# A change to a kernel

A Trainium2 kernel in raw Bass. Each change is traced through the code before it is run; then its result is given, and at the end why.

## The inputs

From the reference program:

~~~python
D_MODEL = 1024
BATCH = 1
SEQ = 256
DEPTH = 2
D_MIX = D_MODEL
SSD_INNER = D_MIX // 2
SSD_HEAD_DIM = 64
SSD_HEADS = SSD_INNER // SSD_HEAD_DIM
SSD_GROUPS = 2
SSD_STATE = 128
SSD_CONV = 4
SSD_CHUNK = 128
SSD_XBC = SSD_INNER + 2 * SSD_GROUPS * SSD_STATE
POOL_WIDTH = D_MIX // 4
POOL_GROUPS = 4
POOL_GROUP_DIM = POOL_WIDTH // POOL_GROUPS
ATTN_WIDTH = D_MIX - SSD_INNER - POOL_WIDTH
ATTN_HEAD_DIM = 64
ATTN_HEADS = ATTN_WIDTH // ATTN_HEAD_DIM
ROPE_DIM = ATTN_HEAD_DIM // 4
ROPE_THETA = 500000.0
MOBA_BLOCK = 256
MOBA_TOPK = 3
MOBA_QCHUNK = 64
D_FF = 2816
RMS_EPS = 1e-6
OFF_Z = 0
OFF_XBC = OFF_Z + SSD_INNER
OFF_DT = OFF_XBC + SSD_XBC
OFF_POOL = OFF_DT + SSD_HEADS
OFF_Q = OFF_POOL + POOL_WIDTH
OFF_K = OFF_Q + ATTN_WIDTH
OFF_V = OFF_K + ATTN_WIDTH
IN_COLS = OFF_V + ATTN_WIDTH
GRID_W = 64
CTX_LEN = 256
HEAD_DIM = 64
N_HEADS_A = 8
N_KV_A = 2
N_HEADS_B = 8
N_KV_B = 2
G_A = N_HEADS_A // N_KV_A
G_B = N_HEADS_B // N_KV_B
QA = N_HEADS_A * HEAD_DIM
def setup_inputs(seed=0):
    out = dict(first_inputs(seed))
    for name, value in second_inputs(seed + 1).items():
        if name != "x":
            out[name + "_2"] = value
    return out
def setup_inputs(seed=0):
    import zlib
    import numpy as np
    out = dict(_drawn_inputs(seed))
    spreads = {}
    factors = {'conv_b': 4.274,
     'ctx_2': 6.201,
     'ada_b_2': 4.182,
     'norm1_g_2': 3.318,
     'norm2_g_2': 3.616,
     'qnorm_a_2': 8.0,
     'knorm_a_2': 8.0,
     'qnorm_b_2': 8.0,
     'knorm_b_2': 8.0,
     'sink_b_2': 8.0}
    for name, (base, spread) in spreads.items():
        noise = np.random.default_rng([zlib.crc32(name.encode()), seed]).standard_normal(out[name].shape)
        drawn = base * np.exp(spread * noise) if base else spread * noise
        out[name] = jnp.asarray(drawn.astype(out[name].dtype))
    for name, factor in factors.items():
        out[name] = (out[name] * factor).astype(out[name].dtype)
    return out
~~~

## The kernel

This version passes the check below. Parts that the changes do not touch are left out, as marked.

~~~python
from contextlib import ExitStack, contextmanager
import numpy as np
import concourse.bass as bass
from concourse import mybir
F32 = mybir.dt.float32
F32R = mybir.dt.float32r
ACT = mybir.ActivationFunctionType
ALU = mybir.AluOpType
AX = mybir.AxisListType.X
P = 128
S = 256
NT = S // P
D = 1024
KD = D // P
DEPTH = 2
# ... lines 16 to 18 left out
FC = 256
FB = FC // P
N1 = F1 // FC
NX = FE // FC
NM = NE * NX
GC = 512
PIECE = 2048
# ... lines 26 to 32 left out
TALL = NE - len(CAPS)
MID = TALL - 1
NWIDE = MID
SLOTS = sum(CAPS)
OFFS = tuple(sum(CAPS[:i]) for i in range(len(CAPS)))
LAST = NE - 1
# ... lines 39 to 109 left out
    def loop(self, engine, label, turns, start=0):
        before = dict(self.count)
# ... lines 112 to 119 left out
def moe_order():
    kinds = "MM" + "NM" * 11 + "M" + "NNN" + "N" + "NNNW" * 13 + "NNW" + "LLW" + "LW" * 11 + "LWW"
    of = {"W": iter([(r, j) for r in range(NWIDE) for j in range(NX)]), "M": iter([(MID, j) for j in range(NX)]),
# ... lines 123 to 140 left out
HOME = [n % 3 if n < FIRST else (n - FIRST + 3) % RAWS for n in range(len(PIECES))]
# ... lines 142 to 147 left out
def build(nc, T, out, mods, kept):
    ctx = ExitStack()
    with ctx:
# ... lines 151 to 158 left out
        sem = Sems()
# ... lines 160 to 162 left out
        x_hi, x_lo = sb("x_hi", [P, KD, S], F32R), sb("x_lo", [P, KD, S], F32R)
        ht_hi, ht_lo = sb("ht_hi", [P, FB, S], F32R), sb("ht_lo", [P, FB, S], F32R)
        res = sb("res", [P, NT, D])
        xn = sb("xn", [P, NT, D])
        gbc = sb("gbc", [P, D])
        gcol = sb("gcol", [P, 4, KD])
        sg = sb("sg", [P, NT, FC])
        hb = sb("hb", [P, NT, FC])
        st = sb("st", [P, 2, NT])
        ident = sb("ident", [P, P])
# ... lines 173 to 178 left out
        mod = sb("mod", [P, KD, S])
# ... lines 180 to 185 left out
        def over(name, at, shape, dt=F32):
            size = 4 * int(np.prod(shape[1:]))
            assert shared_at + at + size <= shared_end, (name, at, size)
            return nc.alloc_sbuf_tensor_at(name, shape, dt, offset=shared_at + at)
# ... lines 190 to 195 left out
        e_hi = over("e_hi", e_at, [P, PIECE], F32R)
        e_lo = over("e_lo", e_at + 4 * PIECE, [P, PIECE], F32R)
        route_at = 4 * (ARENA + KD * S + 2 * P + 3 * P + 2 * S)
        assert e_at + 8 * PIECE <= route_at
        route = over("route", route_at, [P, 1344])
# ... lines 201 to 206 stand in the diff
            n = int(np.prod(shape))
            assert at + n <= ARENA, (at, n)
            ap = arena[:, at:at + n]
# ... lines 210 to 277 left out
        before, count_to = rpart(0, P), rpart(P, P)
# ... lines 279 to 294 left out
        BH = P // 2
# ... lines 296 to 324 left out
        def _(sp):
# ... lines 326 to 343 left out
            def ffn(label, wg, wu, wd, after, ada=None, loaded=False):
                if not loaded:
                    gate_up(wg, wu, 0)
                    gate_up(wg, wu, FC)
                if ada is None:
                    with seen.loop(sp, label, N1 - 2) as i:
                        gate_up(wg, wu, i * FC + 2 * FC)
                        down(wd, i * FC)
                else:
                    sp.wait_ge(sem["res_ready"], seen("res_ready", ada[2] * NT))
                    sp.sem_inc(sem["past_wait"], 1)
                    with seen.loop(sp, label, 4) as i:
                        for q in range(2):
                            sp.wait_ge(sem[f"ada_acc{q}"], seen(f"ada_acc{q}"))
                            sp.sem_inc(sem["past_wait"], 1)
                            sp.dma_start(adaw[:, q], kview(ada[0])[:, :, bass.ds(i * 2 * AC + (ada[1] * 8 + q) * AC, AC)]
                                         ).then_inc(sem[f"ada_in{q}"], 16)
                            gate_up(wg, wu, i * 2 * FC + (2 + q) * FC)
                            down(wd, i * 2 * FC + q * FC)
                    gate_up(wg, wu, (N1 - 1) * FC)
                    down(wd, (N1 - 3) * FC)
                for n in (N1 - 2, N1 - 1):
                    after[n - N1 + 2]()
                    down(wd, n * FC)
            def layer(l):
                W = {k: T[k][l] for k in ("ff1_w_gate", "ff1_w_up", "ff1_w_down", "w_in", "w_out",
                                          "ff2_w_gate", "ff2_w_up", "ff2_w_down")}
                ffn("sp_ff1", W["ff1_w_gate"], W["ff1_w_up"], W["ff1_w_down"],
                    [lambda: plain(W["w_in"], *IN_UNITS[0]), lambda: plain(W["w_in"], *IN_UNITS[1])],
                    ada=(T["ada_w_2"][l], 0, 1), loaded=l > 0)
# ... lines 374 to 419 left out
            for n, (what, c) in enumerate(PIECES):
# ... lines 421 to 427 left out
                to, arrived = raws[HOME[n]], sem[f"m_raw{HOME[n]}"]
# ... lines 429 to 444 left out
        def _(pool):
            seen = Seen()
            seen.count["ada_row"] = 2
            M = mods
# ... lines 449 to 484 left out
            def link(ins):
                ins.then_inc(sem["pool_step"], 1)
                pool.wait_ge(sem["pool_step"], seen("pool_step"))
            def gains_in():
                pool.wait_ge(sem["x_lo"], seen("x_lo", KD))
# ... lines 490 to 493 left out
                    pool.dma_start(gcol[:, i, 0:src.shape[1]], src, allow_slow_non_contiguous=True).then_inc(sem["gain"], 16)
            def row(src):
                pool.wait_ge(sem["res_ready"], seen("res_ready", NT))
                pool.sem_inc(sem["past_wait"], 1)
                pool.dma_start(gbc[:], bc(src)).then_inc(sem["gain_row"], 16)
            def pool_branch(l):
                W = T["pool_w"][l]
# ... lines 501 to 504 left out
                src, dst = a, b
                link(nc.gpsimd.tensor_copy(um[:], a[:, :, PAD:n]))
                for g in range(4):
# ... lines 508 to 514 left out
                    src, dst = dst, src
                nc.gpsimd.tensor_tensor(um[:], pm[:], um[:], ALU.subtract).then_inc(sem["pooled"], 1)
            def mixer_loads(l):
                for dst, src in [(convw, T["conv_w"][l].rearrange("j (c p) -> p j c", p=P)),
# ... lines 519 to 523 left out
                    pool.dma_start(dst, src, allow_slow_non_contiguous=True).then_inc(sem["mix_par"], 16)
            for l in range(DEPTH):
# ... lines 526 to 534 left out
                for c in range(2):
                    pool.dma_start(crow[c], T["ada_b_2"][0][bass.ds(l * D + c * GC, GC)].unsqueeze(0)).then_inc(sem["ctx_bias"], 16)
                pool_branch(l)
                for c in range(2):
                    pool.wait_ge(sem["ctx_row"], seen("ctx_row", 2))
                    pool.sem_inc(sem["past_wait"], 1)
                    pool.dma_start(M[0, 0, bass.ds(l * D + c * GC, GC)].unsqueeze(0), crow[c]).then_inc(sem["ctx_stored"], 16)
                gains_in()
                pool.dma_start(gcol[:, 0, 0:4], colsof(T["ssd_norm"][l]), allow_slow_non_contiguous=True).then_inc(sem["gain"], 16)
                pool.dma_start(gcol[:, 0, 4:6], colsof(T["pool_scale"][l]), allow_slow_non_contiguous=True).then_inc(sem["gain"], 16)
                nc.gpsimd.memset(gcol[:, 0, 6:8], 1.0).then_inc(sem["gain_one"], 1)
# ... lines 546 to 581 left out
        def _(pe):
# ... lines 583 to 591 left out
            def keep_busy(bank, n):
                for _ in range(n):
                    pe.matmul(bank[:, 0:P], ident[:], ident[:], start=True, stop=True)
            def split_in():
                for j in range(2):
                    pe.wait_ge(sem[f"split{j}"], seen(f"split{j}"))
            def wview(n):
# ... lines 599 to 605 stand in the diff
                    fresh[0] = 0
# ... lines 607 to 614 stand in the diff
                                  k == 0, k == KD - 1)
                    if rows and t == 0:
                        ins.then_inc(sem["y0"], 1)
# ... lines 618 to 620 left out
            def plain_tr(outs, n, last=True):
                wh, wl = wview(n)
                m = min(P, n)
                for c, o in enumerate(outs):
                    for k in range(KD):
                        x_in(k)
                        a, b = (w[:, k // 4, k % 4, c * P:c * P + m] for w in (wh, wl))
                        pe.matmul(o, a, x_hi[:, k, :], start=k == 0, stop=False, skip_group_check=True)
                        pe.matmul(o, b, x_hi[:, k, :], start=False, stop=False, skip_group_check=True)
                        ins = pe.matmul(o, a, x_lo[:, k, :], start=False, stop=k == KD - 1, skip_group_check=True)
                if last:
                    ins.then_inc(sem["a_done"], 1)
                    par[0] ^= 1
            def halves(bank):
                return [psum[:, b, h * S:(h + 1) * S] for b in bank for h in range(2)]
# ... lines 636 to 643 stand in the diff
                                  x_hi[:, k, t * P:(t + 1) * P], x_lo[:, k, t * P:(t + 1) * P],
                                  wh, wl, k == 0, k == KD - 1)
                    ins.then_inc(sem["a_done"] if t else sem["gu0"], 1)
                par[0] ^= 1
            def down(first, last):
                if last:
                    keep_busy(MB, 11)
# ... lines 651 to 677 left out
            def ffn(label, n, ada=False):
                gate_up(); turn_hidden()
                gate_up(); down(True, False)
                if ada:
                    column_sum(0)
                turn_hidden()
                with seen.loop(pe, label, (n - 3) // 2 - ada):
                    for q in range(2):
                        gate_up(); down(False, False)
                        if ada:
                            column_sum(1 - q)
                        turn_hidden()
                if ada:
                    gate_up(); down(False, False); column_sum(1); turn_hidden()
                    gate_up(); down(False, False); turn_hidden()
                for _ in range(1 + (n - 3) % 2):
                    gate_up(); down(False, False); turn_hidden()
                down(False, True)
# ... lines 696 to 722 left out
            def moe_gather():
# ... lines 724 to 726 left out
                for r in range(TALL, NE):
                    i = r - TALL
                    _, at = tall(r)
                    for t in range(NT):
                        of = twice[:, t].rearrange("p a n -> p (a n)") if r == LAST else onehot[t][:, at]
                        b, o = (6 + i // 2, (i % 2) * S) if i < 4 else (3, 0)
                        ins = pe.transpose(psum[0:summed(r), b, o + t * P:o + (t + 1) * P], of, ident[:])
                for r in range(TALL, NE):
                    rows, at = tall(r)
# ... lines 736 to 745 left out
            def moe_gate_up(c):
# ... lines 747 to 753 left out
                rows, at = (P, None) if r < TALL or r == LAST else tall(r)
                for t in range(2 if r < TALL else 1):
                    if t and c:
                        pe.wait_ge(sem["m_ht"], c)
                    for k in range(KD):
# ... lines 759 to 764 left out
                        if r == LAST or r == MID and t:
                            both = (x_both if r == LAST else b2)[:, k, :]
# ... lines 767 to 807 left out
            def moe_spread(r):
# ... lines 809 to 820 left out
                for t in range(NT):
                    to = spread[0:rows, r - TALL, t * P:(t + 1) * P]
# ... lines 823 to 827 left out
            def moe_turn(c):
                r, j = ORDER[c]
                to = psum[:, banks_of(c)[0], :]
# ... lines 831 to 861 left out
            def to_x(busy=0, after=5, step=1):
                keep_busy(TB, busy)
                for t in range(NT):
                    pe.wait_ge(sem["xn_ready"], seen("xn_ready"))
                    for k in range(KD):
                        if t and k == KD // 2:
                            pe.wait_ge(sem["xn_ready"], seen("xn_ready"))
                        ins = pe.transpose(psum[:, k // 2, (k % 2) * S + t * P:(k % 2) * S + (t + 1) * P],
                                           xn[:, t, k * P:(k + 1) * P], ident[:])
                        if t and k % 2:
# ... lines 872 to 877 stand in the diff
                split_in(); plain_tr([MB[0:8, 0:S]], 8)
                split_in(); plain_tr(halves((4, 5)), GC)
                split_in(); plain_tr(halves((0, 1)), GC)
# ... lines 881 to 886 left out
                for i in range(2):
                    for t in range(NT):
                        ins = pe.transpose(TB[:, (i * 2 + t) * 8:(i * 2 + t) * 8 + 8],
# ... lines 890 to 906 left out
                def context_sum(bank):
                    event("ctx_row")
                    pe.matmul(bank[0:1, :], four[:], ctx_part, start=True, stop=True).then_inc(sem["ctx_sum"], 1)
# ... lines 910 to 978 left out
                to_x(5, step=2)
                for c in range(2):
                    split_in()
                    plain_tok([psum[:, 2 * t + c, :] for t in range(NT)], GC, rows=c == 1)
# ... lines 983 to 992 stand in the diff
                split_in(); plain_tok([psum[:, b + t, :] for t in range(NT)], GC)
            to_x(after=0)
            event("heads_out")
# ... lines 996 to 1024 left out
            def values(u):
                n, gh, _, bank = values_of(u)
# ... lines 1027 to 1038 left out
            for p in range(PAIRS):
# ... lines 1040 to 1045 left out
                for v in range(2):
# ... lines 1047 to 1049 left out
                    for j in range(4):
                        ins = pe.transpose(psum[:, 4 + v, j * P:(j + 1) * P], prob2[p % 2][:, v, j * P:(j + 1) * P], ident[:])
                    ins.then_inc(sem["pT2_psum"], 1)
            pe.wait_ge(sem["pT2"], 2 * PAIRS)
            values(PAIRS - 2)
# ... lines 1055 to 1061 stand in the diff
                    event("conv_free")
                split_in(); plain_tr(halves((b, b + 1)), GC)
            fresh[0] = 1
            for c in range(2):
                split_in(); plain_tok([psum[:, 2 * t + c, :] for t in range(NT)], GC, rows=c == 1)
            to_x(14)
            split_in(); plain_tr([TB[0:NE, 0:S]], NE)
            pe.wait_ge(sem["m_rows"], 1)
            for t in range(NT):
                ins = pe.transpose(MB[:, t * NE:(t + 1) * NE], lg_rows[:, t * P:(t + 1) * P], ident[0:NE, 0:NE])
# ... lines 1072 to 1074 left out
        def _(act):
# ... lines 1076 to 1078 left out
            def go(*a, **k):
                return nc.scalar.activation(*a, **k)
            def link(ins):
                ins.then_inc(sem["act_step"], 1)
                act.wait_ge(sem["act_step"], seen("act_step"))
            def event(name):
                act.wait_ge(sem[name], seen(name))
# ... lines 1086 to 1102 left out
            def hidden_hi():
                event("t_psum")
                go(ht_hi[:].rearrange("p b s -> p (b s)"), TB, ACT.Copy).then_inc(sem["ht_hi"], 1)
            def period(u, ahead):
# ... lines 1107 to 1111 left out
                go(sg[:, 0, :], psum[:, 4, 0:FC], ACT.Silu).then_inc(sem["sg0"], 1)
# ... lines 1113 to 1115 left out
                go(sg[:, 1, :], psum[:, 5, 0:FC], ACT.Silu).then_inc(sem["sg1"], 1)
            def ffn(label, n, nxt, split=False):
                period(0, None if split else PIECE)
                with seen.loop(act, label, (n - 2) // 2):
                    for _ in range(2):
                        period(1, PIECE)
                if n % 2:
                    period(1, PIECE)
                period(1, nxt)
                split_a()
                act.wait_ge(sem["d_done"], seen("d_free"))
                act.wait_ge(sem["raw2"], seen("raw2", 16))
                go(d_hi[:, 0:D], raw[:, 2, 0:D], ACT.Copy).then_inc(sem["hi"], 1)
                hidden_hi()
                go(d_hi[:, D:2 * D], raw[:, 2, D:2 * D], ACT.Copy).then_inc(sem["hi"], 1)
                table(ACT.Sqrt)
            def table(func):
                c = 1 + (ACT.Sqrt, ACT.Silu, ACT.Exp).index(func)
                go(warm[:, c:c + 1], warm[:, 0:1], func)
            def root(t, width, double):
                go(st[:, 1, t:t + 1], st[:, 0, t:t + 1], ACT.Sqrt, scale=(4.0 if double else 1.0) / width,
                   bias=epsc[:, 1:2] if double else epsc[:, 0:1]).then_inc(sem["root"], 1)
            squared = mod[:].rearrange("p k s -> p (k s)")[:, 0:D]
            def norm_rows(src, wait, double=False, to=lambda t: xn[:, t, :], done="act_step"):
                for t in range(NT):
                    wait(t)
                    go(to(t), src(t), ACT.Square, accum_out=st[:, 0, t:t + 1]).then_inc(sem[done], 1)
                    act.wait_ge(sem[done], seen(done))
                    root(t, D, double)
            def pre_norm(src=lambda t: res[:, t, :], wait=lambda t: event("res_ready")):
# ... lines 1146 to 1151 stand in the diff
                else:
                    unit()
            def ffn_done(n):
                def wait(t):
                    if t == 0:
                        event("y0")
                    else:
                        act.wait_ge(sem["d_done"], seen("y_done", n))
                return wait
            def to_x(shifted=True):
                event("scale")
                for k in range(KD):
                    if k % 2 == 0:
                        event("xt_psum")
                    both = dict(bias=gcol[:, 1, k:k + 1], scale=gcol[:, 3, k:k + 1])
                    ins = go(x_hi[:, k, :], psum[:, k // 2, (k % 2) * S:(k % 2) * S + S], ACT.Identity, **both)
                    if shifted and k % 2:
                        ins = go(mod[:, k, :], psum[:, k // 2, (k % 2) * S:(k % 2) * S + S], ACT.Identity, **both)
                    ins.then_inc(sem["x_hi"], 1)
            def mixer():
# ... lines 1172 to 1201 left out
                go(zs, psum[:, 0:2, :], ACT.Silu).then_inc(sem["z_out"], 1)
# ... lines 1203 to 1208 left out
                go(xn[:, :, 512:768], MB.rearrange("p (t n) -> p t n", t=NT), ACT.Copy).then_inc(sem["pool_out"], 1)
# ... lines 1210 to 1229 left out
                for t in range(NT):
                    root(t, SSD_IN, False)
                act.wait_ge(sem["ctx_stored"], seen("ctx_stored", 32))
                to_x(False)
                split_a()
# ... lines 1235 to 1244 stand in the diff
                post_norm(ffn_done(N1), True)
# ... lines 1246 to 1258 stand in the diff
            for t in range(NT):
                for v in range(2):
                    ins = go(q5[:, t, 0, v], heads(psum[:, 4 + t, v * 256:(v + 1) * 256]), ACT.Copy)
# ... lines 1262 to 1264 left out
            go(qsq3[:, :, 0:512], qq[:, :, 0:512], ACT.Square).then_inc(sem["q_out"], 1)
# ... lines 1266 to 1280 left out
            go(qsq3[:, :, 512:1024], qq[:, :, 512:1024], ACT.Square).then_inc(sem["q_out"], 1)
            go(ksq[:, 512:1024], kk[:, 2:4, :].rearrange("p t n -> p (t n)"), ACT.Square).then_inc(sem["squares"], 1)
            event("head_ssq")
            go(rms, rms, ACT.Sqrt, scale=1.0 / 64, bias=epsc[:, 0:1]).then_inc(sem["head_root"], 1)
# ... lines 1285 to 1289 left out
            go(ksq[:, 0:512], kk[:, 0:2, :].rearrange("p t n -> p (t n)"), ACT.Square).then_inc(sem["squares"], 1)
            event("head_ssq")
            go(ctx_rms, ctx_rms, ACT.Sqrt, scale=1.0 / 64, bias=epsc[:, 0:1]).then_inc(sem["head_root"], 1)
# ... lines 1293 to 1295 left out
            go(x_hi[:, 0:4, :], blocks[:, 0:4], ACT.Copy).then_inc(sem["qk_hi2"], 1)
            go(x_hi[:, 4:8, :], blocks[:, 4:8], ACT.Copy).then_inc(sem["qk_hi2"], 1)
            event("qk2_psum")
            go(k_hi, psum[:, 4:6, :], ACT.Copy).then_inc(sem["qk_hi2"], 1)
            def exps(p):
                act.wait_ge(sem["amax2"], p + 1)
                h = heads_of(p)
                for v in range(2):
                    n = 2 * p + v
                    go(prob2[p % 2][:, v, :], psum[:, 2 * (p % 2) + v, :], ACT.Exp, scale=rms[:, h][:, v:v + 1], bias=sm2[:, 1, n:n + 1],
                       accum_out=sm2[:, 2, n:n + 1]).then_inc(sem["probs2"], 1)
# ... lines 1307 to 1317 left out
            def values_out(n, half=None):
                k, q, at = out_of(n, half)
                act.wait_ge(sem["pv2_psum"], 2 * n + (1 if half == 0 else 2))
                go(out_t[64:P, k, q], psum[64:P, 5 if half else 7, at].rearrange("p (g q) -> p g q", q=P), ACT.Copy).then_inc(sem["out_v1"], 1)
            def out_hi(k, done):
                act.wait_ge(sem["out_v1"], done)
                act.wait_ge(sem["out_v0"], done)
                go(x_hi[:, k:k + 2, :], out_t[:, k:k + 2, :], ACT.Copy).then_inc(sem["x_hi"], 2)
# ... lines 1326 to 1336 left out
            table(ACT.Sqrt)
            for half in range(2):
                values_out(3, half)
                out_hi(4 + 2 * half, 4 + half)
# ... lines 1341 to 1347 stand in the diff
                    split_a()
                unit()
                go(cg, psum[:, 4 + 2 * half:6 + 2 * half, :].rearrange("p b (h s) -> p (b h) s", s=S), ACT.Copy).then_inc(sem["cg"], 1)
# ... lines 1351 to 1355 left out
            for k in range(KD):
                go(x_hi[:, k, :], mod[:, k, :], ACT.Copy).then_inc(sem["x_hi"], 1)
# ... lines 1358 to 1366 left out
            def hi(n):
                what, c = PIECES[n]
                act.wait_ge(sem[f"m_raw{HOME[n]}"], RAW_AT[n])
                if what < 2:
                    if c > 1:
                        act.wait_ge(sem["m_half"], HALVES[c - 1])
                    to = a_hi[:, c % 2, what, :]
                else:
# ... lines 1375 to 1378 left out
                    to = down_hi[c % 2][:]
                of = raws[HOME[n]]
                if n < 2:
                    to, of = a_hi[:, 0, :, n * D:(n + 1) * D], of.rearrange("p (i n) -> p i n", n=D)
                go(to, of, ACT.Copy).then_inc(sem["m_hi"], 1)
            def gathered2(pair):
                act.wait_ge(sem["m_xg"], pair + 1)
                for k in (2 * pair, 2 * pair + 1):
                    of = psum[:, k // 2, (k % 2) * S:(k % 2) * S + P + BH]
# ... lines 1388 to 1390 left out
            def gathered(k):
                act.wait_ge(sem["m_xg"], KD // 2 + k + 1)
                bank = k % 3
                go(xg_hi[:, k, :], psum[:, bank, 0:PLAIN], ACT.Identity, bias=gcol[:, 1, k:k + 1],
                   scale=gcol[:, 3, k:k + 1])
                go(x_both[:, k, 0:P // 2], psum[:, bank, PLAIN:SLOTS], ACT.Identity, bias=gcol[:, 1, k:k + 1],
                   scale=gcol[:, 3, k:k + 1]).then_inc(sem["m_xg_hi"], 1)
# ... lines 1398 to 1416 left out
            def moe_silu(c, t):
# ... lines 1418 to 1420 left out
                if r == LAST or r == MID and t:
# ... lines 1422 to 1425 left out
                    go(sg[0:BH, 0, :], sg[0:BH, 0, :], ACT.Silu).then_inc(sem["m_sg"], 1)
                    return
                go(sg[0:rows, t, :], psum[0:rows, banks_of(c)[t], 0:FC], ACT.Silu).then_inc(sem["m_sg"], 1)
            def moe_hidden_hi(c):
                r, j = ORDER[c]
                act.wait_ge(sem["m_turned"], c + 1)
                of = psum[:, banks_of(c)[0], :]
# ... lines 1433 to 1471 left out
        def _(dve):
# ... lines 1473 to 1476 left out
            dve.sem_inc(sem["x_lo"], KD)
# ... lines 1478 to 1485 left out
            def link(ins):
                ins.then_inc(sem["dve_step"], 1)
                dve.wait_ge(sem["dve_step"], seen("dve_step"))
            def event(name, n=1):
                dve.wait_ge(sem[name], seen(name, n))
# ... lines 1491 to 1494 left out
            def split_piece(j, n=PIECE):
                event("hi")
                V.tensor_tensor(a_lo[:, par[0], j, 0:n], raw[:, j, 0:n], f(a_hi[:, par[0], j, 0:n]),
                                ALU.subtract).then_inc(sem[f"split{j}"], 1)
# ... lines 1499 to 1502 left out
            def split_d():
                event("hi")
                V.tensor_tensor(d_lo[:], raw[:, 2, :], f(d_hi[:]), ALU.subtract).then_inc(sem["split2"], 1)
            def hidden_lo():
                event("ht_hi")
                V.tensor_tensor(ht_lo[:].rearrange("p b s -> p (b s)"), TB, f(ht_hi[:]).rearrange("p b s -> p (b s)"),
                                ALU.subtract).then_inc(sem["ht"], 1)
            def hidden(t, scale):
# ... lines 1511 to 1514 left out
                else:
                    V.scalar_tensor_tensor(hb[:, t, :], sg[:, t, :], scale(t), up, ALU.mult, ALU.mult).then_inc(sem[f"h{t}"], 1)
            def period(u, ahead, scale=None, ada=None):
# ... lines 1518 to 1524 left out
                if ada is not None:
# ... lines 1526 to 1534 left out
                    ins.then_inc(sem[f"ada_acc{ada}"], 1)
                hidden(1, scale)
                if ada is not None:
                    event("ada_sum")
                    event(f"ada_bias{ada}", 16)
                    V.tensor_tensor(adar[:, ada, :], MB[:, 0:AQ], adar[:, ada, :], ALU.add).then_inc(sem["ada_row"], 1)
            def ffn(label, n, nxt, scale=None, ada=False, split=False):
                s = scale or (lambda u: None)
                period(0, None if split else PIECE, s(0))
                with seen.loop(dve, label, (n - 2) // 2) as i:
                    for q in range(2):
                        period(1, PIECE, s(i * 2 + (1 + q)), q if ada else None)
                if n % 2:
                    period(1, PIECE, s(n - 2))
                period(1, nxt, s(n - 1))
                split_a()
                event("hi")
                V.tensor_tensor(d_lo[:, 0:D], raw[:, 2, 0:D], f(d_hi[:, 0:D]), ALU.subtract).then_inc(sem["d_half"], 1)
                hidden_lo()
                event("hi")
                V.tensor_tensor(d_lo[:, D:2 * D], raw[:, 2, D:2 * D], f(d_hi[:, D:2 * D]), ALU.subtract).then_inc(sem["split2"], 1)
                unit_skip(n)
            def pre_norm(src=lambda t: res[:, t, :]):
                for t in range(NT):
                    event("root")
                    link(V.reciprocal(st[:, 1, t:t + 1], st[:, 1, t:t + 1]))
                    for c in (slice(0, D),) if t == 0 else (slice(0, D // 2), slice(D // 2, D)):
                        V.tensor_scalar(xn[:, t, c], src(t)[:, c], st[:, 1, t:t + 1], None, ALU.mult).then_inc(sem["xn_ready"], 1)
            def to_x(n_gain=1, extra=None):
                event("gain", 16 * n_gain)
                if extra:
                    event(extra)
                V.scalar_tensor_tensor(gcol[:, 3, :], gcol[:, 2, :], 1.0, gcol[:, 0, :], ALU.add, ALU.mult).then_inc(sem["scale"], 1)
                for pair in range(KD // 2):
                    event("x_hi", 2)
                    for k in (2 * pair, 2 * pair + 1):
                        of = psum[:, k // 2, (k % 2) * S:(k % 2) * S + S]
                        if n_gain < 3:
                            V.scalar_tensor_tensor(x_lo[:, k, :], of, gcol[:, 3, k:k + 1], f(x_hi[:, k, :]),
                                                   ALU.mult, ALU.subtract).then_inc(sem["x_lo"], 1)
                            continue
                        if k % 2 == 0:
                            link(V.tensor_scalar(mod[:, k, :], of, gcol[:, 3, k:k + 1], gcol[:, 1, k:k + 1], ALU.mult, ALU.add))
                        V.tensor_tensor(x_lo[:, k, :], mod[:, k, :], f(x_hi[:, k, :]), ALU.subtract).then_inc(sem["x_lo"], 1)
            def rows_done(t):
# ... lines 1580 to 1583 left out
            def ffn_done(n):
                def wait(t):
                    if t == 0:
                        event("y0")
# ... lines 1588 to 1593 stand in the diff
                    wait(t)
                    if normed:
                        event("y_squared")
                    link(V.tensor_tensor(xn[:, t, :], Y[:, t, :], gbc[:], ALU.mult))
                    if normed:
                        event("root")
                        link(V.reciprocal(st[:, 1, t:t + 1], st[:, 1, t:t + 1]))
                        ins = V.scalar_tensor_tensor(res[:, t, :], xn[:, t, :], st[:, 1, t:t + 1], res[:, t, :], ALU.mult, ALU.add)
                    else:
                        ins = V.tensor_tensor(res[:, t, :], res[:, t, :], xn[:, t, :], ALU.add)
                    ins.then_inc(sem["res_ready"], 1)
            def mixer():
# ... lines 1606 to 1612 left out
                V.tensor_tensor_scan(b, dts[:, 3 * S:4 * S], dts[:, 2 * S:3 * S], 0.0, ALU.mult, ALU.add).then_inc(sem["acs_rows"], 1)
# ... lines 1614 to 1616 left out
                def taps(name, c0):
                    for j in range(4):
                        for c in range(c0, c0 + 4):
                            src = xT[:, c, j:j + S]
# ... lines 1621 to 1635 left out
                def context_row(c, bank):
# ... lines 1637 to 1640 left out
                    V.tensor_copy(ctx_part, bank).then_inc(sem["ctx_row"], 1)
                def context_add(c, bank):
                    event("ctx_sum")
                    V.tensor_tensor(crow[c], bank[0:1, :], crow[c], ALU.add).then_inc(sem["ctx_row"], 1)
# ... lines 1645 to 1694 left out
                scale = 64.0 ** -0.5
# ... lines 1696 to 1719 left out
                for t in range(NT):
                    ins = V.tensor_tensor(xn[:, t, 768:D].rearrange("p (h d) -> p h d", d=64),
# ... lines 1722 to 1724 left out
                V.tensor_copy(mark(), epsc[:, 0:1]).then_inc(sem["xn_ready"], 3)
                to_x(2, "gain_one")
                split_a()
            dve.wait_ge(sem["x_in"], 16)
            V.tensor_copy(mark(), res[:, 0, 0:1]).then_inc(sem["res_ready"], NT)
            dve.wait_ge(sem["pool_zero"], 8)
# ... lines 1731 to 1740 stand in the diff
                post_norm(ffn_done(N1))
# ... lines 1742 to 1750 stand in the diff
            def gained(t, y):
                x = kk[:, t, y * P:(y + 1) * P].rearrange("p (h d) -> p h d", d=64)
                return V.tensor_tensor(x, x, qkg[:, 2 + y:3 + y, :].broadcast_to(list(x.shape)), ALU.mult)
            tmp = mod[:].rearrange("p k s -> p (k s)").rearrange("p (i h d) -> p i h d", i=4, d=32)
            def turned(x, t, nh):
# ... lines 1756 to 1760 left out
                V.tensor_tensor(x[:, :, :, 0], tmp[:, 0, 0:nh], tmp[:, 1, 0:nh], ALU.subtract)
                return V.tensor_tensor(x[:, :, :, 1], tmp[:, 2, 0:nh], tmp[:, 3, 0:nh], ALU.add)
            def turned_q(y):
# ... lines 1764 to 1770 stand in the diff
            V.tensor_scalar(nsink, nsink, -1.0, None, ALU.mult)
            V.tensor_copy(band_r[:], band[:])
            V.tensor_copy(ident_r, ident[:]).then_inc(sem["band_r"], 1)
            turned_q(0)
            split_a(4 * 256)
            to_x(3)
# ... lines 1777 to 1804 left out
            for y in range(2):
                event("qk_hi2")
                V.tensor_tensor(x_lo[:, 4 * y:4 * y + 4, :], blocks[:, 4 * y:4 * y + 4], f(x_hi[:, 4 * y:4 * y + 4, :]),
                                ALU.subtract).then_inc(sem["q_split2"], 1)
            event("qk_hi2")
            V.tensor_tensor(k_lo, psum[:, 4:6, :], f(k_hi), ALU.subtract).then_inc(sem["q_split2"], 1)
# ... lines 1811 to 1822 left out
            def normed(p):
# ... lines 1824 to 1833 left out
            def values_out(n, half=None):
                k, q, at = out_of(n, half)
                dve.wait_ge(sem["pv2_psum"], 2 * n + (1 if half == 0 else 2))
                V.tensor_copy(out_t[0:64, k, q], psum[0:64, 4 if half else 6, at].rearrange("p (g q) -> p g q", q=P)).then_inc(sem["out_v0"], 1)
            def out_lo(k):
                event("x_hi", 2)
                V.tensor_tensor(x_lo[:, k:k + 2, :], out_t[:, k:k + 2, :], f(x_hi[:, k:k + 2, :]), ALU.subtract).then_inc(sem["x_lo"], 2)
            maxima(0)
            for p in range(PAIRS):
                if p + 1 < PAIRS:
                    maxima(p + 1)
                normed(p)
# ... lines 1846 to 1851 left out
            values_out(3, 0)
            out_lo(4)
            values_out(3, 1)
# ... lines 1855 to 1862 stand in the diff
            V.memset(zT[:, :, S + 1:S + 2], 0.0)
            banks = ((4, 2, 0), (6, 4, 2))
            def blocks4(b):
# ... lines 1866 to 1893 left out
            for k in range(KD):
                event("x_hi")
                V.tensor_tensor(x_lo[:, k, :], mod[:, k, :], f(x_hi[:, k, :]), ALU.subtract).then_inc(sem["x_lo"], 1)
# ... lines 1897 to 1904 left out
            V.tensor_copy(lg_rows, TB[0:NE, 0:S]).then_inc(sem["m_rows"], 1)
# ... lines 1906 to 1921 left out
            V.tensor_tensor(picked, f1, f2, ALU.add).then_inc(sem["m_picked"], 1)
            V.tensor_tensor(m[:, :, 0:1], m[:, :, 2:3], m[:, :, 1:2], ALU.subtract).then_inc(sem["top2"], 1)
# ... lines 1924 to 1933 left out
            def piece_lo(n):
# ... lines 1935 to 1937 left out
                of = raws[HOME[n]]
                if n < 2:
                    h, o = (w[:, 0, :, n * D:(n + 1) * D] for w in (a_hi, a_lo))
                    of = of.rearrange("p (i n) -> p i n", n=D)
                V.tensor_tensor(o, of, f(h), ALU.subtract).then_inc(sem["m_split"], 1)
# ... lines 1943 to 1964 left out
            for t in range(NT):
                for r in range(TALL, NE):
                    rows, at = tall(r)
# ... lines 1968 to 1980 left out
            def gathered_lo(k):
                bank = k % 3
# ... lines 1983 to 2003 left out
            def moe_hidden(c, t):
# ... lines 2005 to 2012 left out
                if r == LAST or r == MID and t:
                    both = sg[0:BH].rearrange("p a n -> p (a n)")
# ... lines 2015 to 2023 left out
            def moe_hidden_lo(c):
                r, j = ORDER[c]
                dve.wait_ge(sem["m_ht_hi"], c + 1)
                of = psum[:, banks_of(c)[0], :]
# ... lines 2028 to 2033 left out
                else:
                    rows, _ = tall(r)
                    to = ht_hi[:, :, P // 2:P] if r == LAST else ht_lo[:, :, 0:rows]
# ... lines 2037 to 2102 left out
def kernel(**inputs):
# ... lines 2104 to 2112 left out
    T = {}
    for name, a in arrays.items():
        T[name] = nc.dram_tensor(f"in_{name}", a.shape, F32, kind="ExternalInput").ap()
# ... lines 2116 to 2121 left out
~~~

## The check

Each version is built for the chip and then run in the instruction-level simulator with its race detector on. The run must end, and the outputs must be finite and agree with the reference within bounds. A version can fail by a data race, a semaphore race, a deadlock, NaN or inf, wrong values, a read of memory that it has not written, or a refusal by the build. The simulator fills memory that was never written with NaN and refuses most reads of bytes that still belong to an earlier tile.

## Change 1, to the kernel above

~~~diff
--- before.py
+++ after.py
@@ -201,6 +201,9 @@
         psum = ctx.enter_context(nc.psum_tensor("psum", [P, 8, 512], F32))
         Y = psum[:, 0:4, :].rearrange("p (t h) n -> p t (h n)", t=NT)
         TB, MB = psum[:, 6, :], psum[:, 7, :]
+        def tile_block(t, k):
+            bank = ((0, 1, 6, 7), (2, 3, 0, 1))[t][k // 2]
+            return psum[:, bank, k % 2 * P:k % 2 * P + P]
         def f(ap):
             return ap.bitcast(F32)
         def area(at, *shape):
@@ -599,7 +602,12 @@
                 b = par[0]
                 return [w[:, b, :, 0:4 * n].rearrange("p j (k n) -> p j k n", n=n) for w in (a_hi, a_lo)]
             fresh = [0]
+            by_tile = [0]
             def x_in(k):
+                if by_tile[0]:
+                    if k % 2 == 0:
+                        pe.wait_ge(sem["x_lo"], seen("x_lo"))
+                    by_tile[0] -= k == KD - 1
                 if fresh[0] and (fresh[0] == 1 or k % 2 == 0):
                     pe.wait_ge(sem["x_lo"], seen("x_lo", fresh[0]))
                 if k == KD - 1:
@@ -607,8 +615,11 @@
             def plain_tok(outs, n, c0=0, w=None, last=True, rows=False):
                 w = w or n
                 wh, wl = wview(n)
+                tiles = by_tile[0]
                 for t in range(NT):
                     for k in range(KD):
+                        if tiles and (t, k) == (0, 5):
+                            turn_tile(1)
                         x_in(k)
                         ins = mm3(outs[t], x_hi[:, k, t * P:(t + 1) * P], x_lo[:, k, t * P:(t + 1) * P],
                                   wh[:, k // 4, k % 4, c0:c0 + w], wl[:, k // 4, k % 4, c0:c0 + w],
@@ -636,8 +647,11 @@
             def gate_up():
                 split_in()
                 b = par[0]
+                tiles = by_tile[0]
                 for t in range(NT):
                     for k in range(KD):
+                        if tiles and (t, k) == (0, 5):
+                            turn_tile(1)
                         x_in(k)
                         wh, wl = (w[:, b, :, k * FC:(k + 1) * FC] for w in (a_hi, a_lo))
                         ins = mm3(psum[:, 4 + t, :].rearrange("p (a n) -> p a n", n=FC),
@@ -872,6 +886,19 @@
                             ins.then_inc(sem["xt_psum"], 1)
                 keep_busy(TB, after)
                 fresh[0] = step
+            def turn_tile(t):
+                pe.wait_ge(sem["xn_ready"], seen("xn_ready"))
+                for k in range(KD):
+                    if t and k == KD // 2:
+                        pe.wait_ge(sem["xn_ready"], seen("xn_ready"))
+                    ins = pe.transpose(tile_block(t, k), xn[:, t, k * P:(k + 1) * P], ident[:])
+                    if k % 2:
+                        ins.then_inc(sem["xt_psum"], 1)
+            def first_tile(busy, after):
+                keep_busy(TB, busy)
+                turn_tile(0)
+                keep_busy(psum[:, 4, :], after)
+                by_tile[0] = NT
             def event(name):
                 pe.wait_ge(sem[name], seen(name))
             def mixer():
@@ -983,10 +1010,14 @@
             pe.wait_ge(sem["ident_in"], 16)
             pe.wait_ge(sem["pool_zero"], 8)
             for l in range(DEPTH):
-                to_x(); ffn("pe_ff1", N1, True)
+                if l == 0:
+                    to_x()
+                else:
+                    first_tile(14, 6)
+                ffn("pe_ff1", N1, True)
                 to_x(16); mixer()
-                to_x(12); ffn("pe_ff2", N1, True); keep_busy(TB, 16)
-            to_x()
+                first_tile(3, 10); ffn("pe_ff2", N1, True); keep_busy(TB, 16)
+            first_tile(14, 6)
             for n, b in enumerate((4, 6, 4)):
                 if n == 2:
                     event("heads_out")
@@ -1055,7 +1086,7 @@
             fresh[0] = 1
             for c in range(2):
                 split_in(); plain_tok([psum[:, 2 * t + c, :] for t in range(NT)], GC, rows=c == 1)
-            to_x(20); ffn("pe_ffn", N1)
+            first_tile(3, 10); ffn("pe_ffn", N1)
             to_x(30)
             for c, b in enumerate((4, 2, 0, 6, 4, 2)):
                 if c >= 4:
@@ -1146,6 +1177,38 @@
                 norm_rows(src, wait)
             def post_norm(wait, double=False):
                 norm_rows(lambda t: Y[:, t, :], wait, double, lambda t: squared, "y_squared")
+            def tile_out(t, shifted):
+                at = slice(t * P, (t + 1) * P)
+                for k in range(KD):
+                    if k % 2 == 0:
+                        event("xt_psum")
+                    both = dict(bias=gcol[:, 1, k:k + 1], scale=gcol[:, 3, k:k + 1])
+                    ins = go(x_hi[:, k, at], tile_block(t, k), ACT.Identity, **both)
+                    if k % 2:
+                        if shifted:
+                            ins = go(mod[:, k, at], tile_block(t, k), ACT.Identity, **both)
+                        ins.then_inc(sem["x_hi"], 1)
+            def by_tiles(wait=None, double=False, shifted=True, apart=False):
+                def rows(t, src, to, done):
+                    go(to, src, ACT.Square, accum_out=st[:, 0, t:t + 1]).then_inc(sem[done], 1)
+                    act.wait_ge(sem[done], seen(done))
+                    root(t, D, double and done == "y_squared")
+                def post(t):
+                    if wait:
+                        wait(t)
+                        rows(t, Y[:, t, :], squared, "y_squared")
+                def pre(t):
+                    event("res_ready")
+                    rows(t, res[:, t, :], xn[:, t, :], "act_step")
+                post(0)
+                if apart:
+                    pre(0); post(1)
+                else:
+                    post(1); pre(0)
+                event("scale")
+                tile_out(0, shifted)
+                pre(1)
+                tile_out(1, shifted)
             def rows_done(t):
                 if t == 0:
                     event("y0")
@@ -1235,10 +1298,10 @@
             act.wait_ge(sem["pool_zero"], 8)
             table(ACT.Sqrt)
             for l in range(DEPTH):
-                pre_norm()
                 if l == 0:
+                    pre_norm()
                     split_a()
-                to_x(False)
+                    to_x(False)
                 act.wait_ge(sem["consts_in"], 1)
                 go(cs[:].rearrange("p k r -> p r k"), small[:, 128:144].rearrange("p (r k) -> p r k", k=KD), ACT.Silu).then_inc(sem["silu_c"], 1)
                 ffn("act_ff1", N1, 4 * 8, l > 0)
@@ -1246,13 +1309,12 @@
                 pre_norm(); to_x(False); mixer()
                 unit()
                 split_a()
-                post_norm(rows_done)
-                pre_norm(); to_x(False); table(ACT.Silu); ffn("act_ff2", N1, PIECE)
-                post_norm(ffn_done(N1), True)
+                by_tiles(rows_done, shifted=False, apart=True)
+                table(ACT.Silu); ffn("act_ff2", N1, PIECE)
+                by_tiles(ffn_done(N1), True, l == DEPTH - 1)
             q5 = qq.rearrange("p t (y g v d) -> p t y v g d", y=2, v=2, d=64)
             def heads(ap):
                 return ap.rearrange("p (g d) -> p g d", d=64)
-            pre_norm(); to_x()
             act.wait_ge(sem["ctx_in"], 16)
             pre_norm(lambda t: ctxr[:, t, :], lambda t: None)
             unit()
@@ -1341,7 +1403,7 @@
             unit()
             split_a()
             unit()
-            pre_norm(); to_x(); table(ACT.Silu); ffn("act_ffn", N1, PIECE)
+            by_tiles(apart=True); table(ACT.Silu); ffn("act_ffn", N1, PIECE)
             pre_norm(); to_x()
             for half in range(2):
                 if half:
@@ -1588,6 +1650,60 @@
                     else:
                         dve.wait_ge(sem["d_done"], seen("y_done", n))
                 return wait
+            def by_tiles(wait, normed=True, n_gain=1, apart=False):
+                def gained(t):
+                    wait(t)
+                    if normed:
+                        event("y_squared")
+                    link(V.tensor_tensor(xn[:, t, :], Y[:, t, :], gbc[:], ALU.mult))
+                def inverse(t):
+                    event("root")
+                    link(V.reciprocal(st[:, 1, t:t + 1], st[:, 1, t:t + 1]))
+                def added(t):
+                    if normed:
+                        ins = V.scalar_tensor_tensor(res[:, t, :], xn[:, t, :], st[:, 1, t:t + 1], res[:, t, :], ALU.mult, ALU.add)
+                    else:
+                        ins = V.tensor_tensor(res[:, t, :], res[:, t, :], xn[:, t, :], ALU.add)
+                    ins.then_inc(sem["res_ready"], 1)
+                def pre(t):
+                    inverse(t)
+                    for c in (slice(0, D),) if t == 0 else (slice(0, D // 2), slice(D // 2, D)):
+                        V.tensor_scalar(xn[:, t, c], res[:, t, c], st[:, 1, t:t + 1], None, ALU.mult).then_inc(sem["xn_ready"], 1)
+                def tile_lo(t, pairs):
+                    at = slice(t * P, (t + 1) * P)
+                    for pair in pairs:
+                        event("x_hi")
+                        for k in (2 * pair, 2 * pair + 1):
+                            of = tile_block(t, k)
+                            if n_gain < 3:
+                                ins = V.scalar_tensor_tensor(x_lo[:, k, at], of, gcol[:, 3, k:k + 1], f(x_hi[:, k, at]),
+                                                             ALU.mult, ALU.subtract)
+                                continue
+                            if k % 2 == 0:
+                                link(V.tensor_scalar(mod[:, k, at], of, gcol[:, 3, k:k + 1], gcol[:, 1, k:k + 1], ALU.mult, ALU.add))
+                            ins = V.tensor_tensor(x_lo[:, k, at], mod[:, k, at], f(x_hi[:, k, at]), ALU.subtract)
+                        ins.then_inc(sem["x_lo"], 1)
+                event("gain_row", 16)
+                gained(0)
+                if normed:
+                    inverse(0)
+                added(0)
+                if not apart:
+                    gained(1)
+                    if normed:
+                        inverse(1)
+                event("gain", 16 * n_gain)
+                V.scalar_tensor_tensor(gcol[:, 3, :], gcol[:, 2, :], 1.0, gcol[:, 0, :], ALU.add, ALU.mult).then_inc(sem["scale"], 1)
+                pre(0)
+                if apart:
+                    gained(1)
+                    tile_lo(0, (0, 1))
+                    if normed:
+                        inverse(1)
+                added(1)
+                tile_lo(0, (2, 3) if apart else range(4))
+                pre(1)
+                tile_lo(1, range(4))
             def post_norm(wait, normed=True):
                 event("gain_row", 16)
                 for t in range(NT):
@@ -1731,10 +1847,10 @@
             dve.wait_ge(sem["ident_in"], 16)
             V.reduce_sum(four, ident[:, 0:P:P // 4], AX)
             for l in range(DEPTH):
-                pre_norm()
                 if l == 0:
+                    pre_norm()
                     split_a()
-                to_x()
+                    to_x()
                 dve.wait_ge(sem["consts_in"], 1)
                 event("silu_c")
                 ffn("dve_ff1", N1, 4 * 8, ada=True, split=l > 0)
@@ -1742,9 +1858,9 @@
                 pre_norm(); to_x(); mixer()
                 unit_skip()
                 split_a()
-                post_norm(rows_done)
-                pre_norm(); to_x(); ffn("dve_ff2", N1, PIECE, ada=True)
-                post_norm(ffn_done(N1))
+                by_tiles(rows_done, apart=True)
+                ffn("dve_ff2", N1, PIECE, ada=True)
+                by_tiles(ffn_done(N1), n_gain=3 if l == DEPTH - 1 else 1)
             def scaled(x, n, c):
                 x = x.rearrange("p t (h d) -> p (t h) d", d=64)
                 return V.tensor_tensor(x, x, rms[:, c:c + n].unsqueeze(2).broadcast_to([P, n, 64]), ALU.mult)
@@ -1764,7 +1880,6 @@
                 event("q_gained")
                 for t in range(NT):
                     link(turned(qq[:, t, y * 512:(y + 1) * 512], t, 8))
-            pre_norm(); to_x(3)
             pre_norm(lambda t: ctxr[:, t, :])
             event("att_in", 16 * 10)
             split_a()
@@ -1855,8 +1970,7 @@
             out_lo(6)
             unit_skip()
             split_a()
-            post_norm(rows_done, False)
-            pre_norm(); to_x(3); ffn("dve_ffn", N1, PIECE)
+            by_tiles(rows_done, False, 3, True); ffn("dve_ffn", N1, PIECE)
             post_norm(ffn_done(N1), False)
             pre_norm(); to_x(3)
             V.memset(zT[:, :, 0:1], 0.0)
~~~

### Trace

1. The diff by hunk.
- `tile_block(t, k)`: tile 0 in PSUM banks 0, 1, 6, 7; tile 1 in banks 2, 3, 0, 1; 128 columns each.
- PE `x_in`: a `by_tile` mode with one `x_lo` wait per even k.
- `plain_tok`, `gate_up`: `turn_tile(1)` at (t, k) = (0, 5).
- PE `turn_tile`, `first_tile`: waits on `xn_ready`, increments of `xt_psum`, dummy matmuls into TB and bank 4.
- PE main: `first_tile` replaces `to_x` for ff1 of layer 1, each ff2, attention, `pe_ffn`.
- ACT `tile_out`, `by_tiles`, main: `x_hi`, `mod`, `st`, `xn`, `squared`; `y_squared`, `root`, `res_ready`, `scale`, `x_hi`.
- DVE `by_tiles`, main: `xn`, `res`, `st`, `gcol`, `x_lo`, `mod`; `gain_row`, `gain`, `xn_ready`, `x_lo`.

2. Counts per call. `xn_ready`: DVE 1 + 2, PE waits 1 + 2. `xt_psum`: 8 increments, 8 ACT events. `x_hi`: 8 and 8. `x_lo`: DVE 8 increments; PE waits at k = 0, 2, 4, 6 of both tiles, `by_tile` going 2, 1, 0. The total stays KD = 8, so the pool's `seen("x_lo", KD)` is met. `res_ready` 2 and 2; `root` 4 and 4 when normed, 2 and 2 for `by_tiles(apart=True)` on ACT against `by_tiles(rows_done, False, 3, True)` on DVE. Call sites number five on each engine: ACT and DVE after mixer 0, ff2 0, mixer 1, ff2 1 and before the last ffn; PE ff2 0, ff1 1, ff2 1, attention, `pe_ffn`. They pair up.

3. Cycle? PE stops at k = 5 for `xn_ready` of tile 1, having needed `x_lo` pairs 0 to 2. In both modes DVE runs `tile_lo(0, ...)` fully before `pre(1)`, and these need only `turn_tile(0)` and ACT `tile_out(0)`. ACT `pre(1)` needs `added(1)`, which DVE issues after at most pairs 0, 1. With `apart`, `inverse(1)` needs root of `post(1)`, issued by ACT before `tile_out(0)`. `scale` is issued before DVE `pre(0)`. No cycle forms.

4. Tile 0 transposes into banks 0, 1, which are `Y[:, 0]`. PE waits `xn_ready` of `pre(0)`; DVE has run `gained(0)` with `link`, after `y_squared`. Both readers of Y0 are finished. Banks 2, 3 (`Y[:, 1]`) are written in `turn_tile(1)` after `xn_ready` of `pre(1)`, which follows `gained(1)` and its `y_squared` wait.

5. Tile 1, k = 4..7, reuses banks 0, 1. Tile 0's pairs 0, 1 there were read by ACT, then by DVE, and PE waited `x_lo` counts 1, 2 at k = 0, 2. The k = 4 `xn_ready` wait also follows all `tile_lo(0)`. Closed by those waits.

6. Bank collisions. One bank per pair: PE writes both halves, increments `xt_psum` on the odd k; ACT reads both, increments `x_hi` after the odd k; DVE then reads. The Trainium skill (PSUM — Partial Sum Buffer) states that any two engines on one bank and quadrant collide, and that matmuls complete in program order while the ACT and DVE queues are FIFO. Each bank passes PE, ACT, DVE in a chain. In the old `to_x` the same hand-over existed per bank, here with 256 columns.

7. Banks 6, 7 for tile 0. `keep_busy(TB, busy)` precedes the transposes on PE. Earlier TB readers (`hidden_hi`, `hidden_lo`) precede `pre(0)` on their engines, and the final `down` needs `ht`. MB's last reader, the `adar` add, is before `by_tiles` on DVE. Next writers: `turn_hidden` into TB follows `gate_up`, which waited all 8 `x_lo`. `column_sum(0)` comes later still. Ordered.

8. Attention: `for n, b in enumerate((4, 6, 4))` with `plain_tok` into `psum[:, b + t]`. n = 0 uses banks 4, 5 and consumes `by_tile` fully; banks 6, 7 are written at n = 1, after `x_lo` count 8. `turn_tile(1)` inside the open group of bank 4 targets banks 2, 3, 0, 1, so the written-bits of bank 4 survive. The following `to_x(after=0)` writes banks 0 to 3 after all tile 1 reads.

9. `keep_busy(psum[:, 4, :], after)`. Who still reads bank 4? After an ffn the Silu and `hidden` reads precede the last `down`. After the mixer and attention, ACT and DVE readers (`values_out(3, 1)` on bank 4, for example) precede `by_tiles` in program order, with linked waits in between, and PE has waited `xn_ready`. The dummy starts and stops its own group; the k = 0 matmul restarts with `start`.

10. `squared` aliases `mod`: flat columns 0..1023, that is `mod[:, 0:4, :]`. ACT writes it in `post(t)`, waits `y_squared`, and both posts come before `event("scale")` and `tile_out(0)`. DVE's write `mod[:, 0, at]` waits `x_hi` from `tile_out`. With `shifted` True, `apart` is False, or `wait` is None. No overlap in time. `shifted` matches `n_gain` 3 at `l == DEPTH - 1` and at the last call.

11. `st[:, 1, t]`. Not apart: ACT root post0, post1, pre0, pre1; DVE `inverse(0)`, `inverse(1)`, `pre(0)`, `pre(1)`: same order. Root pre0 overwrites column 0 after `res_ready` from `added(0)`, its reader. Root pre1 follows `added(1)`. Apart: ACT post0, pre0, post1, pre1; DVE inverse 0, pre 0, inverse 1, pre 1. Matching. Root post1 against the earlier DVE reader of column 1 is ordered through the previous phase's `x_hi` chain. `st[:, 0, t]` is rewritten in `pre(t)` after `res_ready`, which follows root post t.

12. `xn`. ACT `pre(t)` squares into `xn[:, t]` after `added(t)` read it; DVE `pre(t)` writes after `root`; PE reads after `xn_ready`. DVE reads `res[:, t]` written by its own `added(t)`: ordered through `res_ready`, ACT, `root`. `gained` and `inverse` are linked before `added`; `inverse(1)` keeps its link.

13. `gcol[:, 3]` is written without a link, read by `tile_lo` after `event("x_hi")`, itself behind ACT's `event("scale")`. The `gain` wait now comes before `added(1)`. Does the pool deliver `gain` only after `res_ready` reaches tile 1? `gains_in` waits on `x_lo` of the previous stage, but `row()` waits `res_ready` + NT, and ada rows feed two of the three gains. `row` for a post-norm waits the previous stage's pair. If a `row` waiting on this stage's pair stood before `gains_in`, the pool would block; the pool's call order is left out. The printed `gains_in` alone shows no such dependency.

14. `x_hi`, `x_lo` overwrite: tile 1 columns are written while PE reads tile 0 columns, disjoint SBUF ranges. Earlier readers finished before `y0`. `consts_in` and `silu_c` lines keep their places. ACT `event("res_ready")` for layer 0 is kept under `l == 0`. `gbc` is replaced by the pool after `added(1)`, behind `gained(1)`. Operands: one PSUM input per DVE op, fp32 transposes, all legal.

15. Weighing. Counts agree, no cycle shows in the printed lines, every reused bank has an ordering wait. The riskiest new access is tile 1's transposes into banks 0, 1 and 2, 3 in mid-accumulation, closed by `pe.wait_ge(sem["xn_ready"], seen("xn_ready"))` in `turn_tile`. The open point is the pool's order for `gain`. The forecast is a pass.

Verdict before the run: it passes the check (chance of passing: 77 in 100).

### Result

The version passed the check. It also gave the right result on a Trainium2 chip.

## Why change 1 passed

A near version failed with a data race:

~~~text
PsumBankConflict: PSUM bank conflict (core 0): DVE READ(psum) and the earlier Activation READ(psum) both use PSUM bank 0, partitions 0-31, and nothing orders them: the earlier instruction is Activation instruction #173 and engine DVE is only synchronized with Activation instructions through #171.
Prior Instruction I-15684 : ACT Activation out=[dt.float32r@x_hi_set+768:[[2048, 128], [1, 128]]] in=[dt.float32@psum_set+384:[[4096, 128], [1, 128]], dt.float32@gcol_set+11:[[32, 128], [1, 1]], dt.float32@gcol_set+27:[[32, 128], [1, 1]], 0] func=ActivationFunctionType.Identity  update:S[x_hi]++1
[cut]
~~~

From that version to this one:

~~~diff
--- before.py
+++ after.py
@@ -202,4 +202,7 @@
         Y = psum[:, 0:4, :].rearrange("p (t h) n -> p t (h n)", t=NT)
         TB, MB = psum[:, 6, :], psum[:, 7, :]
+        def tile_block(t, k):
+            bank = ((0, 1, 6, 7), (2, 3, 0, 1))[t][k // 2]
+            return psum[:, bank, k % 2 * P:k % 2 * P + P]
         def f(ap):
             return ap.bitcast(F32)
@@ -889,11 +892,11 @@
                     if t and k == KD // 2:
                         pe.wait_ge(sem["xn_ready"], seen("xn_ready"))
-                    ins = pe.transpose(Y[:, t, k * P:(k + 1) * P], xn[:, t, k * P:(k + 1) * P], ident[:])
-                    if k % 4 == 3:
+                    ins = pe.transpose(tile_block(t, k), xn[:, t, k * P:(k + 1) * P], ident[:])
+                    if k % 2:
                         ins.then_inc(sem["xt_psum"], 1)
             def first_tile(busy, after):
                 keep_busy(TB, busy)
                 turn_tile(0)
-                keep_busy(TB, after)
+                keep_busy(psum[:, 4, :], after)
                 by_tile[0] = NT
             def event(name):
@@ -1178,11 +1181,11 @@
                 at = slice(t * P, (t + 1) * P)
                 for k in range(KD):
-                    if k % 4 == 0:
+                    if k % 2 == 0:
                         event("xt_psum")
                     both = dict(bias=gcol[:, 1, k:k + 1], scale=gcol[:, 3, k:k + 1])
-                    ins = go(x_hi[:, k, at], Y[:, t, k * P:(k + 1) * P], ACT.Identity, **both)
+                    ins = go(x_hi[:, k, at], tile_block(t, k), ACT.Identity, **both)
                     if k % 2:
                         if shifted:
-                            ins = go(mod[:, k, at], Y[:, t, k * P:(k + 1) * P], ACT.Identity, **both)
+                            ins = go(mod[:, k, at], tile_block(t, k), ACT.Identity, **both)
                         ins.then_inc(sem["x_hi"], 1)
             def by_tiles(wait=None, double=False, shifted=True, apart=False):
@@ -1672,5 +1675,5 @@
                         event("x_hi")
                         for k in (2 * pair, 2 * pair + 1):
-                            of = Y[:, t, k * P:(k + 1) * P]
+                            of = tile_block(t, k)
                             if n_gain < 3:
                                 ins = V.scalar_tensor_tensor(x_lo[:, k, at], of, gcol[:, 3, k:k + 1], f(x_hi[:, k, at]),
~~~

The change could most easily have broken at the hand-over of a PSUM bank from ACT `tile_out` to DVE `tile_lo`. The rule, stated by the Trainium skill (PSUM — Partial Sum Buffer) and applied by the message, is that two engines may not use one bank and quadrant unordered, even two readers of different columns.

The near version read `Y[:, t, k * P:(k + 1) * P]`, which packs four blocks of 128 columns into a 512-column bank: k = 0 to 3 of tile 0 all lie in bank 0. ACT increments `x_hi` after each odd k, so DVE's first `event("x_hi")` covers k = 0 and 1 only, while ACT goes on reading k = 2 and 3 from that bank. The message fits: `psum_set+384` is 3 × 128, `x_hi_set+768` is 3 × 256, `gcol_set+11` is 8 + 3, so I-15684 is ACT's k = 3 read, #173, and #171 is likely k = 1. The DVE read is cut; likely pair 0.

`bank = ((0, 1, 6, 7), (2, 3, 0, 1))[t][k // 2]` gives each pair its own bank, so one `x_hi` increment ends ACT's use of it. The old `to_x` was protected likewise by `psum[:, k // 2, ...]`. Tile 1's reuse of banks 0 and 1 follows the `xn_ready` waits in `turn_tile`.

The trace in hindsight. Step 6 decided it: one bank per pair, passed from PE to ACT to DVE, which is what the near version lacked. Two sentences of the trace are false, though neither hid a fault. Step 14's "Earlier readers finished before `y0`" fails where `plain_tok` runs with `rows`: it increments `y0` after tile 0's matmuls, and tile 1's matmuls still read the tile 1 columns of `x_hi` and `x_lo`; the overwrite is ordered by ACT's `xt_psum` wait, whose transposes PE issues after those matmuls. Step 7's "MB's last reader, the `adar` add" holds only after an ff2: the mixer's ACT copy out of `MB`, and `values_out(3, 0)` on bank 7 before the last ffn, read it later, and they too precede `by_tiles` in ACT's program order. Step 15 named the reuse of banks 0 to 3 as the riskiest access; the near version shows the ACT and DVE hand-over was where it broke. The pass settles step 13's doubt: the pool's order of `row` and `gains_in` does not block. Steps 7 and 9 rested partly on left-out lines (`down`, `turn_hidden`, `column_sum`, the mixer's and attention's readers of bank 4), step 14's `gbc` claim on the left-out pool order, and step 11's "previous phase's `x_hi` chain" was asserted without being traced.

To carry over. When transposed blocks are repacked in PSUM and read first by ACT and then by DVE, list which blocks share a bank and check that the increment DVE waits on comes after ACT's last read of that whole bank, not only of the columns DVE reads.
